# A change to a kernel

A Trainium2 kernel in raw Bass. Each change is traced through the code before it is run; then its result is given, and at the end why.

## The inputs

From the reference program:

~~~python
D_MODEL = 1024
BATCH = 1
SEQ = 256
DEPTH = 2
GRID_W = 64
CTX_LEN = 256
EPS = 1e-6
D_FF = 2816
LRU_WIDTH = 512
LRU_HEADS = 8
LRU_HEAD_DIM = LRU_WIDTH // LRU_HEADS
CONV_WIDTH = 4
CONV_LEFT = 2
RG_C = 8.0
MLP_GROUPS = 4
MLP_GROUP_DIM = 128
MLP_WIDTH = MLP_GROUPS * MLP_GROUP_DIM
CHUNK = 128
ROWS_PER_CHUNK = CHUNK // GRID_W
MIX_WIDTH = LRU_WIDTH + MLP_WIDTH
IN_PROJ_WIDTH = 2 * LRU_WIDTH + 2 * MLP_WIDTH
N_MOD = 9
kernel_name = "hybrid_rglru_chunkmlp_macaron_dit"
_drawn_inputs = setup_inputs
def setup_inputs(seed: int = 0) -> dict:
    key = jax.random.key(seed)
    ks = jax.random.split(key, 32)
    f32 = jnp.float32
    def nrm(k, shape, s):
        return jax.random.normal(k, shape, f32) * s
    def gain(k, shape):
        return 1.0 + 0.02 * jax.random.normal(k, shape, f32)
    u = jax.random.uniform(ks[20], (DEPTH, 2, LRU_WIDTH), f32, minval=0.9, maxval=0.999)
    a0 = u ** (1.0 / RG_C)
    lru_lambda = jnp.log(a0) - jnp.log1p(-a0)
    return {
        "x": nrm(ks[0], (BATCH, SEQ, D_MODEL), 1.0),
        "c": nrm(ks[1], (BATCH, D_MODEL), 1.0),
        "ctx": nrm(ks[2], (BATCH, CTX_LEN, D_MODEL), 1.0),
        "c_ctx": nrm(ks[3], (D_MODEL,), 1.0),
        "w_ada": nrm(ks[4], (DEPTH, D_MODEL, N_MOD * D_MODEL), 0.5 * D_MODEL ** -0.5),
        "b_ada": nrm(ks[5], (DEPTH, N_MOD * D_MODEL), 0.02),
        "ffn1_norm_g": gain(ks[6], (DEPTH, D_MODEL)),
        "ffn1_w_in": nrm(ks[7], (DEPTH, D_MODEL, 2 * D_FF), D_MODEL ** -0.5),
        "ffn1_w_out": nrm(ks[8], (DEPTH, D_FF, D_MODEL), D_FF ** -0.5),
        "mix_norm_g": gain(ks[9], (DEPTH, D_MODEL)),
        "w_in_mix": nrm(ks[10], (DEPTH, D_MODEL, IN_PROJ_WIDTH), D_MODEL ** -0.5),
        "lru_conv_w": nrm(ks[11], (DEPTH, CONV_WIDTH, LRU_WIDTH), CONV_WIDTH ** -0.5),
        "lru_conv_b": nrm(ks[12], (DEPTH, LRU_WIDTH), 0.02),
        "lru_w_r": nrm(ks[13], (DEPTH, 2, LRU_HEADS, LRU_HEAD_DIM, LRU_HEAD_DIM), LRU_HEAD_DIM ** -0.5),
        "lru_b_r": nrm(ks[14], (DEPTH, 2, LRU_WIDTH), 0.02),
        "lru_w_i": nrm(ks[15], (DEPTH, 2, LRU_HEADS, LRU_HEAD_DIM, LRU_HEAD_DIM), LRU_HEAD_DIM ** -0.5),
        "lru_b_i": nrm(ks[16], (DEPTH, 2, LRU_WIDTH), 0.02),
        "lru_lambda": lru_lambda,
        "sgu_norm_g": gain(ks[17], (DEPTH, MLP_WIDTH)),
        "sgu_w": nrm(ks[18], (DEPTH, MLP_GROUPS, CHUNK, CHUNK), CHUNK ** -0.5),
        "sgu_b": nrm(ks[19], (DEPTH, MLP_GROUPS, CHUNK), 0.02),
        "w_out_mix": nrm(ks[21], (DEPTH, MIX_WIDTH, D_MODEL), MIX_WIDTH ** -0.5),
        "ffn2_norm_g": gain(ks[22], (DEPTH, D_MODEL)),
        "ffn2_w_in": nrm(ks[23], (DEPTH, D_MODEL, 2 * D_FF), D_MODEL ** -0.5),
        "ffn2_w_out": nrm(ks[24], (DEPTH, D_FF, D_MODEL), D_FF ** -0.5),
        "final_norm_g": gain(ks[25], (D_MODEL,)),
    }
def setup_inputs(seed=0):
    import zlib
    import numpy as np
    out = dict(_drawn_inputs(seed))
    spreads = {}
    factors = {'ffn1_norm_g': 8.0,
     'mix_norm_g': 3.915,
     'lru_b_r': 37.353,
     'lru_b_i': 32.555,
     'sgu_norm_g': 8.0,
     'sgu_b': 8.0,
     'ffn2_norm_g': 8.0,
     'final_norm_g': 7.949,
     'lru_conv_b': 3.174}
    for name, (base, spread) in spreads.items():
        noise = np.random.default_rng([zlib.crc32(name.encode()), seed]).standard_normal(out[name].shape)
        drawn = base * np.exp(spread * noise) if base else spread * noise
        out[name] = __import__('jax').numpy.asarray(drawn.astype(out[name].dtype))
    for name, factor in factors.items():
        out[name] = (out[name] * factor).astype(out[name].dtype)
    return out
~~~

## The kernel

This version passes the check below. Parts that the changes do not touch are left out, as marked.

~~~python
from contextlib import ExitStack
import numpy as np
import concourse.bass as bass
from concourse import mybir
F32 = mybir.dt.float32
F32R = mybir.dt.float32r
ACT = mybir.ActivationFunctionType
ALU = mybir.AluOpType
AX_X = mybir.AxisListType.X
P = 128
D = 1024
KD = D // P
SEQ = 256
T = 512
DFF = 2816
KF = DFF // P
DEPTH = 2
LT = 4
NMOD = 9
EPS = 1e-6
RING = 4
SLOT = 8 * P
UP_SLOTS = 2 * KF
DOWN_SLOTS = 24
IN_SLOTS = 16
OUT_SLOTS = 8
LAYER_SLOTS = 2 * (UP_SLOTS + DOWN_SLOTS) + IN_SLOTS + OUT_SLOTS
SLOTS = DEPTH * LAYER_SLOTS
# ... lines 29 to 37 stand in the diff
ADA_RING = 2
LAT0 = 112
# ... lines 40 to 48 left out
def schedule():
    at, slot, mod, ring, ffn, tile = {}, 0, 0, 0, 0, 0
# ... lines 51 to 59 stand in the diff
                at[l, "out"] = dict(slot=slot, tile=tile)
                slot += OUT_SLOTS
            else:
                f = int(part[3])
                mods = RING_MODS[l, f]
# ... lines 65 to 68 left out
                at[l, "down", f] = dict(slot=slot, ffn=ffn, tile=tile)
# ... lines 70 to 74 left out
AT = schedule()
def build(nc, x_t, params, head_w, ada_w, weights, gate_w, sgu_w, sgu_b, out):
    with ExitStack() as ctx:
        def sb(name, shape, dt=F32, scope=ctx):
            return scope.enter_context(nc.sbuf_tensor(name, shape, dt))
        def sem(name):
            return ctx.enter_context(nc.semaphore(name))
        res = sb("res", [P, KD, T])
        with ExitStack() as ada_scope:
            ada_z = sb("ada_z", [P, KD, SLOT], F32, ada_scope)
        z_hi = sb("z_hi", [P, KD, T], F32R)
        z_lo = sb("z_lo", [P, KD, T], F32R)
        raw = sb("raw", [P, RING, SLOT])
        w_hi = sb("w_hi", [P, RING, SLOT], F32R)
        w_lo = sb("w_lo", [P, RING, SLOT], F32R)
# ... lines 90 to 93 left out
        scr = sb("scr", [P, 3, T])
        mods = sb("mods", [P, DEPTH * NMOD * KD, 2])
        n_gain = sb("n_gain", [P, DEPTH * 3, KD, 2])
        n_shift = sb("n_shift", [P, DEPTH * 3, KD, 2])
# ... lines 98 to 100 left out
        ident = sb("ident", [P, P])
        ones = sb("ones", [P, P])
        lam_t = sb("lam_t", [P, 6, DEPTH * 2 * LT])
        half_b = sb("half_b", [P, 2, DEPTH * 2 * LT])
        tok = sb("tok", [P, 4])
        tokr = sb("tokr", [P, 4])
        mhalf = sb("mhalf", [P, 4])
# ... lines 108 to 132 left out
        bank = [ctx.enter_context(nc.psum_tensor(f"bank{i}", [P, 512], F32)) for i in range(8)]
        pa, po, p_ada, p_misc = bank[0:4], bank[4:6], bank[6], bank[7]
# ... lines 135 to 137 left out
        hi_ready, lo_ready, slot_done = sem("hi_ready"), sem("lo_ready"), sem("slot_done")
        pre_in = [sem(f"pre_in{i}") for i in range(4)]
        acc_done, acc_read, pre_done = sem("acc_done"), sem("acc_read"), sem("pre_done")
        turned, mods_ready = sem("turned"), sem("mods_ready")
        head_in = [sem(f"head_in{i}") for i in range(KD)]
        head_sum, head_mm, head_turned = sem("head_sum"), sem("head_mm"), sem("head_turned")
        par_in, x_in, out_done, mix_in = sem("par_in"), sem("x_in"), sem("out_done"), sem("mix_in")
        const_ready, cvec_ready = sem("const_ready"), sem("cvec_ready")
        prepped, pool_chain, dve_chain, act_chain = sem("prepped"), sem("pool_chain"), sem("dve_chain"), sem("act_chain")
# ... lines 147 to 156 stand in the diff
        gelu_ready, vvar_ready, vrstd_ready = sem("gelu_ready"), sem("vvar_ready"), sem("vrstd_ready")
        vn_ready, spatial_mm, zz_ready = sem("vn_ready"), sem("spatial_mm"), sem("zz_ready")
        y_ready, y_hi_ready, y_lo_ready = sem("y_ready"), sem("y_hi_ready"), sem("y_lo_ready")
        lam_ready, bd_zero, pad_zero = sem("lam_ready"), sem("bd_zero"), sem("pad_zero")
        block = ctx.enter_context(nc.Block())
        def moving(w, lo=0, n=None):
            at = lo + (LAT0 if w == SEQ else 0)
            return slice(at, at + (w if n is None else n))
        HID0 = 2
        ACC0 = 1
        MODS0 = 1
        HID_LO0 = 1
        def dft(n):
            return SEQ if n >= 5 else T
        def gate_banks(l, u):
# ... lines 172 to 177 stand in the diff
                if isinstance(s, int) and s >= SLOTS:
                    return
                if not isinstance(s, int) or s >= RING:
                    sp.wait_ge(lo_ready, s - (RING - 1))
                src = weights[s] if isinstance(s, int) else weights[bass.ds(s, 1)].rearrange("a p n -> p (a n)")
                sp.dma_start(raw[:, r, :], src).then_inc(raw_in[r], 16)
            def piece(mod, p, r):
                u = mod * KD + 2 * (p % 4) + r
                c = slice((p // 4) * HALF, (p // 4 + 1) * HALF)
                src = ada_w[u, :, c] if isinstance(u, int) else ada_w[bass.ds(u, 1), :, c].rearrange("a p n -> p (a n)")
                sp.dma_start(ada_raw[:, r, :], src).then_inc(ada_in[r], 16)
            def piece_dma(at, i, p):
                if p < KD - 1:
                    mod = at["mod"] + i
                elif isinstance(i, int) and i == at["mods"] - 1:
# ... lines 193 to 195 left out
                    mod = nxt[0]["mod"]
                else:
                    mod = at["mod"] + i + 1
                for r in range(2):
                    sp.wait_ge(acc_done, ((at["ring"] + i) * KD + p) * 4 + 2 * r + 2)
                    piece(mod, (p + 1) % KD, r)
# ... lines 202 to 207 stand in the diff
                def body(i):
                    for q in range(4):
# ... lines 210 to 235 left out
            for l in range(DEPTH):
                for f in range(2):
                    up, down = AT[l, "up", f], AT[l, "down", f]
# ... lines 239 to 254 left out
                    if f == 0:
                        sp.wait_ge(slot_done, down["slot"] + DOWN_SLOTS)
                        for a in range(2):
                            sp.dma_start(bd[64 * a:64 * a + 64, :, 64 * a:64 * a + 64], gate_w[l, a]).then_inc(mix_in, 16)
                        sp.dma_start(ws[:], sgu_w[l]).then_inc(mix_in, 16)
                        sp.dma_start(bs[:], sgu_b[l].partition_broadcast(P)).then_inc(mix_in, 16)
                        body = stage(AT[l, "in"]["slot"])
                        run(body, IN_SLOTS // 4, 0)
                        sp.wait_ge(slot_done, AT[l, "out"]["slot"])
                        for i in range(2):
# ... lines 265 to 280 stand in the diff
                    m = pe.matmul(dst[32 * j:32 * j + 32, 0:256], c_cols[:, k, :], w[:, :, j, :],
                                  start=(k == 0), stop=(k == KD - 1), tile_position=(0, 32 * j))
                return m
            def ring_sum(at, i, h):
                if h == 0:
                    pe.wait_ge(mods_ready, MODS0 + at["mod"] + i)
                pe.wait_ge(acc_done, ((at["ring"] + i) * 2 + h + 1) * 16)
                w = ada_acc.rearrange("p s (b j i) -> p s b j i", b=4, j=4)
                for s in range(2):
                    for j in range(4):
                        m = pe.matmul(p_ada[32 * j:32 * j + 32, h * P:(h + 1) * P], sel[:, s, :], w[:, s, :, j, :],
# ... lines 292 to 333 stand in the diff
                pe.wait_ge(head_in[b], 16)
                w = ada_head[:, b, :].rearrange("p (k m j i) -> p k m j i", k=KD, m=2, j=4)
                for k in range(KD):
                    for j in range(4):
# ... lines 338 to 353 stand in the diff
                at = AT[l, "up", f]
                n = 3 * l + 2 * f
                w = dft(n)
                def slot(i, p):
# ... lines 358 to 360 left out
                    if q % 2 == 0:
                        pe.wait_ge(hid_ready, HID0 - 1 + j2)
# ... lines 363 to 369 stand in the diff
                    slot(0, p)
                if at["mods"]:
# ... lines 372 to 397 left out
            def in_stage(l):
                at = AT[l, "in"]
                n = 3 * l + 1
                wl = SEQ if l == DEPTH - 1 else T
                sets = 2 if wl == SEQ else 1
                pe.wait_ge(hid_ready, HID0 + KF * (2 * l + 1))
                first_slots(n, at["slot"], x_bank[0:SIDE])
                for q in range(SIDE, IN_SLOTS):
# ... lines 406 to 412 stand in the diff
                        pe.wait_ge(copy_ready, 8 * l + t + 3)
                    if q == 12:
                        pe.wait_ge(vn_ready, l + 1)
                    w = T if kind == 0 else wl
# ... lines 417 to 425 left out
                    else:
                        dst = {0: x_bank, 2: (po * 2), 3: pa}[kind][t]
                        for k in range(KD):
                            m = product(dst[:, 0:w], k, q % 4, z_hi[:, k, 0:w], z_lo[:, k, 0:w], k == 0, k == KD - 1)
                    m.then_inc(slot_done, 1)
                    if GATE_LAG <= q < GATE_LAG + 8:
                        u = q - GATE_LAG
                        t_, d_ = u // 2, u % 2
                        pe.wait_ge(xc_ready, 4 * l + t_ + 1)
# ... lines 435 to 441 stand in the diff
                            m = pe.matmul(dst[:], bd[:, kind_ * 8 + d_ * 4 + t_, :], xc[:, t_, :], start=True, stop=True)
                        m.then_inc(gate_mm, 1)
                    if q >= 12:
# ... lines 445 to 449 left out
                        dst = (p_ada, p_misc)[g % 2]
# ... lines 451 to 454 left out
            def out_stage(l):
# ... lines 456 to 466 left out
                for k in range(KD):
                    pe.wait_ge(y_lo_ready, KD * l + k + 1)
                    for q in range(2):
                        m = product(po[q][:, 0:w], k, q, y_hi[:, k, moving(w)], y_lo[:, k, moving(w)], k == 0, k == KD - 1)
                        if k == KD - 1:
                            m.then_inc(slot_done, 1)
                for q in range(2, 4):
                    slot(0, q)
                for q in range(4):
# ... lines 476 to 482 stand in the diff
                down_stage(l, 0)
                norm(3 * l + 1)
                in_stage(l)
                out_stage(l)
                norm(3 * l + 2)
# ... lines 488 to 491 left out
        def _(act):
            def split_hi(s, r):
# ... lines 494 to 497 left out
                act.activation(w_hi[:, r, :], raw[:, r, :], ACT.Copy).then_inc(hi_ready, 1)
            def hi_in_loop(base, i, per, q):
                r = q % RING
                act.wait_ge(raw_in[r], 16 * ((base + q) // RING + 2) + i * (16 * per // RING))
# ... lines 502 to 530 stand in the diff
                w = dft(3 * l + 2 * f)
                with act.Fori(0, UP_SLOTS // 4) as i:
                    for q in range(4):
                        j = at["ffn"] * KF + i * 2 + q // 2
                        act.wait_ge(slot_done, at["slot"] + 1 + i * 4 + q)
                        if q % 2 == 0:
                            hi_in_loop(at["slot"], i, 4, q)
                            act.activation(scr[:, q // 2, 0:w], pa[q][:, 0:w], ACT.Silu).then_inc(silu_ready, 1)
                        else:
                            hi_in_loop(at["slot"], i, 4, q)
                            act.wait_ge(hid_ready, HID0 + 1 + j)
                            act.activation(h_hi[:, bass.ds(i * 2 + q // 2, 1), moving(w)].rearrange("p a n -> p (a n)"),
                                           scr[:, 2, 0:w], ACT.Copy).then_inc(hid_hi_ready, 1)
            def down_stage(l, f):
# ... lines 545 to 552 stand in the diff
                wl = SEQ if l == DEPTH - 1 else T
                ns = wl // SEQ
                for q in range(IN_SLOTS):
                    act.wait_ge(slot_done, at["slot"] + q + 1)
# ... lines 557 to 597 left out
                    for k in {14: (0, 1), 15: range(2, KD)}.get(q, ()):
                        act.wait_ge(y_ready, 8 * l + k + 1)
                        src = y_lru if k < 4 else y_sgu
                        act.activation(y_hi[:, k, moving(wl)], src[:, k % 4, 0:wl], ACT.Copy).then_inc(y_hi_ready, 1)
            def out_stage(l):
# ... lines 603 to 610 stand in the diff
            act.activation(lam_t[:, 1, :], lam_t[:, 0, :], ACT.Exp, scale=-1.0).then_inc(lam_ready, 1)
            act.activation(c_cols[:, :, 0:2], par[:, C_CVEC:C_CVEC + 2 * KD].rearrange("p (k s) -> p k s", s=2),
# ... lines 613 to 630 left out
        def _(dve):
# ... lines 632 to 636 left out
            def split_lo(s, r):
                if isinstance(s, int) and s >= SLOTS:
                    return
                dve.wait_ge(hi_ready, s + 1)
                dve.tensor_tensor(w_lo[:, r, :], raw[:, r, :], w_hi[:, r, :].bitcast(F32), ALU.subtract).then_inc(lo_ready, 1)
            def ada_turn(mod):
                dve.wait_ge(mods_ready, MODS0 + mod)
                dve.transpose(ada_turned.rearrange("p b r -> p (b r)"), p_ada[:, 0:256]).then_inc(turned, 1)
                dve.wait_ge(turned, mod + 1)
# ... lines 646 to 652 stand in the diff
                    dve.wait_ge(prepped, 6 * l + 2 * norm_i + 1)
                for s in range(streams(w)):
# ... lines 655 to 664 stand in the diff
                        if d > 1:
                            dve.wait_ge(head_sum, d - 1)
# ... lines 667 to 708 stand in the diff
                                  (p_ada, p_misc)[b % 2][:, 0:64]).then_inc(head_turned, 1)
                    dve.wait_ge(head_turned, b + 1)
                    def bias(m):
                        c = C_BADA + m * KD + b
                        return par[:, c:c + 1].to_broadcast([P, 2])
# ... lines 714 to 717 left out
                    if b == KD - 1:
                        m.then_inc(mods_ready, MODS0)
                        dve.wait_ge(mods_ready, MODS0)
                    else:
                        link(m)
# ... lines 723 to 740 stand in the diff
                def slot(i, p):
                    q = p % 4
                    s = at["slot"] + i * 4 + p
                    dve.wait_ge(slot_done, s + 1)
# ... lines 745 to 786 left out
            def down_stage(l, f):
                at = AT[l, "down", f]
                w = dft(3 * l + 2 * f)
                for q in range(DOWN_SLOTS):
# ... lines 791 to 797 stand in the diff
                    dve.wait_ge(pad_zero, l + 1)
                o = xc[:, t, :].rearrange("p (s n) -> p s n", s=2)
                c = C_CONV + l * 5 * LT + t
                link(dve.tensor_scalar(o, xpad[:, t % 2, :, 0:SEQ], par[:, c:c + 1], par[:, c + 4 * LT:c + 4 * LT + 1],
# ... lines 802 to 832 left out
            def spatial_gate(l, g, wl):
                m4 = wl // P
                dve.wait_ge(spatial_mm, 4 * l + g + 1)
                src = (p_ada, p_misc)[g % 2][:, 0:wl].rearrange("p (m j) -> p m j", j=P)
# ... lines 837 to 856 left out
            def in_stage(l):
# ... lines 858 to 860 left out
                for q in range(IN_SLOTS):
# ... lines 862 to 906 left out
                    if q == 15:
# ... lines 908 to 916 left out
                        split_lo(s, q % 4)
            def out_stage(l):
                at = AT[l, "out"]
                w = SEQ if l == DEPTH - 1 else T
# ... lines 921 to 927 stand in the diff
                dve.tensor_tensor(lam_t[:, 0, :], lam_t[:, 0, :], lam, ALU.max).then_inc(lam_ready, 1)
                dve.wait_ge(lam_ready, 2)
                link(dve.tensor_scalar(lam_t[:, 2, :], lam_t[:, 1, :], 2.0, None, ALU.add))
# ... lines 931 to 962 left out
        def _(pool):
# ... lines 964 to 971 left out
            def prep_norm(l, i):
# ... lines 973 to 980 left out
                pool.tensor_tensor(n_gain[:, n, :, :], n_gain[:, n, :, :],
                                   par[:, g:g + KD].unsqueeze(2).to_broadcast([P, KD, 2]), ALU.mult).then_inc(prepped, 1)
            def prep_gate(l, i):
                n = 3 * l + i
                at = ADA_ORDER.index((l, 3 * i + 2))
                pool.wait_ge(mods_ready, MODS0 + at + 1)
                a = at * KD
                link(pool.tensor_tensor(gates[:, n, :, :], mods[:, a:a + KD, :], bias_of(l, 3 * i + 2), ALU.add))
                pool.tensor_scalar(gates[:, n, :, :], gates[:, n, :, :], 1.0 if i == 1 else 0.5, None,
# ... lines 990 to 1011 stand in the diff
                link(pool.tensor_scalar(tok[:, 0:m4], bn2[:, 0:m4, 1], EPS, None, ALU.add))
                pool.tensor_tensor(tokr[:, 0:m4], tok[:, 0:m4], mhalf[:, 0:m4], ALU.pow).then_inc(vrstd_ready, 1)
            def zero_blocks(l):
                pool.wait_ge(slot_done, AT[l, "in"]["slot"])
                pool.memset(xpad[:, :, :, 0:2], 0.0)
                pool.memset(xpad[:, :, :, 2 + SEQ:3 + SEQ], 0.0).then_inc(pad_zero, 1)
# ... lines 1018 to 1044 left out
def _weight_stream(w_in, w_out, w_in_mix, w_out_mix):
# ... lines 1046 to 1049 left out
    for f in range(2):
        up = w_in[f].reshape(KD, P, 2, KF, P).transpose(3, 2, 1, 0, 4).reshape(UP_SLOTS, P, SLOT)
        down = np.zeros((KD, P, 24, P), w_out[f].dtype)
        down[:, :, :KF] = w_out[f].reshape(KF, P, KD, P).transpose(2, 1, 0, 3)
        down = down.reshape(KD, P, 3, SLOT).transpose(0, 2, 1, 3).reshape(DOWN_SLOTS, P, SLOT)
# ... lines 1055 to 1094 left out
~~~

## The check

Each version is built for the chip and then run in the instruction-level simulator with its race detector on. The run must end, and the outputs must be finite and agree with the reference within bounds. A version can fail by a data race, a semaphore race, a deadlock, NaN or inf, wrong values, a read of memory that it has not written, or a refusal by the build. The simulator fills memory that was never written with NaN and refuses most reads of bytes that still belong to an earlier tile.

## Change 1, to the kernel above

~~~diff
--- before.py
+++ after.py
@@ -29,9 +29,11 @@
 ADA_ORDER = [(0, 2), (0, 3), (0, 4), (0, 6), (0, 7), (0, 5), (0, 8), (1, 0), (1, 1), (1, 3),
              (1, 2), (1, 4), (1, 6), (1, 7), (1, 5), (1, 8)]
 assert sorted(ADA_ORDER) == [(l, m) for l in range(DEPTH) for m in range(NMOD)][2:]
-RING_MODS = {(0, 0): 5, (0, 1): 3, (1, 0): 3, (1, 1): 0}
+RING_MODS = {(0, 0): 5, (0, 1): 5, (1, 0): 5, (1, 1): 0}
+GAP_NORMS = (1,)
 GATE_LAG = 2
 SIDE = 2
+UP_SIDE = 3
 HEAD_SIDE = 4
 MIX_HI_DVE = range(6, 10)
 HALF = D // 2
@@ -51,9 +53,8 @@
     for l in range(DEPTH):
         for i, part in enumerate(("ffn0", "mix", "ffn1")):
             n = 3 * l + i
-            if n:
-                at["norm", n] = dict(mod=mod)
-                mod += 1
+            at["norm", n] = dict(mod=mod, gap=n in GAP_NORMS)
+            mod += n in GAP_NORMS
             if part == "mix":
                 at[l, "in"] = dict(slot=slot)
                 slot += IN_SLOTS
@@ -147,10 +148,11 @@
         silu_ready, hid_ready = sem("silu_ready"), sem("hid_ready")
         hid_hi_ready, hid_lo_ready = sem("hid_hi_ready"), sem("hid_lo_ready")
         res_ready, sq_ready, sqsum_ready = sem("res_ready"), sem("sq_ready"), sem("sqsum_ready")
+        res_lat_ready, sq_lat_ready = sem("res_lat_ready"), sem("sq_lat_ready")
         ss_done, var_ready, rstd_ready = sem("ss_done"), sem("var_ready"), sem("rstd_ready")
-        diag_ready, bcast_done = sem("diag_ready"), sem("bcast_done")
+        bcast_done = sem("bcast_done")
         zt_ready, z_hi_ready, z_full_ready = sem("zt_ready"), sem("z_hi_ready"), sem("z_full_ready")
-        z_ready = [sem("z_even_ready"), sem("z_odd_ready")]
+        z_head_ready, z_even_ready, z_odd_ready = sem("z_head_ready"), sem("z_even_ready"), sem("z_odd_ready")
         copy_ready, xc_ready, gate_mm = sem("copy_ready"), sem("xc_ready"), sem("gate_mm")
         ti_ready, exp_ready = sem("ti_ready"), sem("exp_ready")
         sqrt_ready, scan_ready = sem("sqrt_ready"), sem("scan_ready")
@@ -172,6 +174,18 @@
             return pa[2:4] if l == DEPTH - 1 and u % 2 else [p_ada, p_misc]
         def streams(width):
             return 1 if width == SEQ else 2
+        def halves(n):
+            return sum(streams(dft(i)) for i in range(n))
+        def gaps(n):
+            return sum(i <= n for i in GAP_NORMS)
+        def pieces(n):
+            both = streams(dft(n)) == 2
+            head = [(0, 0), (1, 0), (0, 1), (1, 1)] if n and both else []
+            return head + [(k, s) for k in range(KD) for s in range(1 + both) if (k, s) not in head]
+        def z_piece(n, k, s):
+            return KD * halves(n) + pieces(n).index((k, s)) + 1
+        def bcast_bank(n, s):
+            return p_misc if n and s else po[1]
         @block.sync
         def _(sp):
             def slot_dma(s, r):
@@ -202,6 +216,8 @@
             def pre_dma(n, pairs):
                 for i in pairs:
                     u = AT["norm", n]["mod"] * KD + 2 * i
+                    if not AT["norm", n]["gap"]:
+                        return
                     sp.dma_start(ada_z[:, 2 * i:2 * i + 2, :],
                                  ada_w[u:u + 2].rearrange("a p n -> p a n")).then_inc(pre_in[i], 16)
             def stage(base):
@@ -265,16 +281,16 @@
                             pre_dma(3 * l + 2, (2 * i, 2 * i + 1))
                             body(IN_SLOTS // 4 + i)
             for k in range(0, KD, 2):
-                sp.wait_ge(zt_ready, 6 * KD + k + 2)
+                sp.wait_ge(zt_ready, KD * halves(3 * DEPTH) + k + 2)
                 sp.dma_start(out[:, k:k + 2, :], res[:, k:k + 2, 0:SEQ]).then_inc(out_done, 16)
             sp.wait_ge(out_done, 16 * KD // 2)
         @block.tensor
         def _(pe):
             def product(bank_ap, blk, r, rhs_hi, rhs_lo, start, stop):
                 c = slice(blk * P, (blk + 1) * P)
-                pe.matmul(bank_ap, w_hi[:, r, c], rhs_hi, start=start, stop=False)
-                pe.matmul(bank_ap, w_hi[:, r, c], rhs_lo, start=False, stop=False)
-                return pe.matmul(bank_ap, w_lo[:, r, c], rhs_hi, start=False, stop=stop)
+                pe.matmul(bank_ap, w_hi[:, r, c], rhs_hi, start=start, stop=False, skip_group_check=True)
+                pe.matmul(bank_ap, w_hi[:, r, c], rhs_lo, start=False, stop=False, skip_group_check=True)
+                return pe.matmul(bank_ap, w_lo[:, r, c], rhs_hi, start=False, stop=stop, skip_group_check=True)
             def ada_unit(dst, data, k):
                 w = data.rearrange("p (b j i) -> p b j i", b=KD, j=4)
                 for j in range(4):
@@ -292,42 +308,67 @@
                                       start=(s == 0), stop=(s == 1), tile_position=(0, 32 * j))
                 m.then_inc(acc_read, 1)
             def gap_unit(n, k):
-                if n == 3 * DEPTH:
-                    return
                 if k == 0:
                     pe.wait_ge(mods_ready, MODS0 + AT["norm", n]["mod"])
                 if k % 2 == 0:
-                    pe.wait_ge(pre_in[k // 2], 16 * n)
+                    pe.wait_ge(pre_in[k // 2], 16 * gaps(n))
                 m = ada_unit(p_ada, ada_z[:, k, :], k)
                 if k == KD - 1:
                     m.then_inc(pre_done, 1)
+            def sums(dst, src, s, start, stop):
+                for j in range(2):
+                    m = 2 * s + j
+                    mm = pe.matmul(dst[:, j:j + 1], scr[:, src, m * P:(m + 1) * P], ones[:, 0:1],
+                                   start=start and j == 0, stop=stop, skip_group_check=True)
+                return mm
+            def spread(dst, s):
+                for j in range(2):
+                    m = 2 * s + j
+                    mm = pe.matmul(dst[:, m * P:(m + 1) * P], tokr[:, m:m + 1].to_broadcast([P, P]), ident[:],
+                                   start=True, stop=True)
+                return mm
+            def head_norm():
+                pe.wait_ge(const_ready, 1)
+                pe.wait_ge(head_sum, KD - 1)
+                for m in range(T // P):
+                    mm = pe.matmul(po[0][:, m:m + 1], scr[:, 2, m * P:(m + 1) * P], ones[:, 0:1],
+                                   start=(m == 0), stop=True, skip_group_check=True)
+                mm.then_inc(ss_done, 2)
+                pe.wait_ge(rstd_ready, 2)
+                spread(po[1], 0)
+                spread(po[1], 1).then_inc(bcast_done, 2)
             def norm(n):
-                w = dft(n)
-                if n == 0:
-                    pe.wait_ge(const_ready, 1)
-                if n == 0:
-                    pe.wait_ge(head_sum, KD - 1)
-                    for m in range(w // P):
-                        mm = pe.matmul(po[0][:, m:m + 1], scr[:, 2, m * P:(m + 1) * P], ones[:, 0:1],
-                                       start=(m == 0), stop=True, skip_group_check=True)
-                else:
+                both = streams(dft(n)) == 2
+                gap = AT["norm", n]["gap"] if n < 3 * DEPTH else False
+                done = halves(n)
+                if gap:
                     for k in range(0, 2):
                         gap_unit(n, k)
-                    pe.wait_ge(sqsum_ready, 6 * n)
-                    pe.wait_ge(res_ready, HID0 + KD * n)
-                    for src in (2, 1):
-                        if src == 1:
-                            pe.wait_ge(sq_ready, KD * (n + 1))
-                        for m in range(w // P):
-                            mm = pe.matmul(po[0][:, m:m + 1], scr[:, src, m * P:(m + 1) * P], ones[:, 0:1],
-                                           start=(src == 2 and m == 0), stop=(src == 1), skip_group_check=True)
-                mm.then_inc(ss_done, 1)
-                for k in range(2, 5 if n else 2):
-                    gap_unit(n, k)
-                pe.wait_ge(diag_ready, n + 1)
-                pe.matmul(po[1][:, 0:w], ones[:], scr[:, 0, 0:w], start=True, stop=True).then_inc(bcast_done, 1)
-                for k in range(5, KD if n else 5):
-                    gap_unit(n, k)
+                pe.wait_ge(sqsum_ready, 6 * n)
+                pe.wait_ge(res_ready, HID0 + KD * n - 1)
+                sums(p_misc, 2, 0, True, False)
+                if both:
+                    sums(po[0], 2, 1, True, False)
+                    pe.wait_ge(sq_lat_ready, n)
+                else:
+                    pe.wait_ge(sq_ready, KD * (n + 1))
+                sums(p_misc, 1, 0, False, True).then_inc(ss_done, 1)
+                if both:
+                    pe.wait_ge(sq_ready, KD * (n + 1))
+                    sums(po[0], 1, 1, False, True).then_inc(ss_done, 1)
+                if gap:
+                    for k in range(2, 5):
+                        gap_unit(n, k)
+                pe.wait_ge(rstd_ready, done + 1)
+                spread(bcast_bank(n, 0), 0).then_inc(bcast_done, 1)
+                if gap:
+                    for k in range(5, 7):
+                        gap_unit(n, k)
+                if both:
+                    pe.wait_ge(rstd_ready, done + 2)
+                    spread(bcast_bank(n, 1), 1).then_inc(bcast_done, 1)
+                if gap:
+                    gap_unit(n, KD - 1)
             def head_unit(b):
                 if b >= 2:
                     pe.wait_ge(head_turned, b - 1)
@@ -338,16 +379,44 @@
                         m = pe.matmul((p_ada, p_misc)[b % 2][32 * j:32 * j + 32, 0:64], c_cols[:, k, :], w[:, k, :, j, :],
                                       start=(k == 0), stop=(k == KD - 1), tile_position=(0, 32 * j))
                 m.then_inc(head_mm, 1)
+            def z_wait(n, k):
+                both = streams(dft(n)) == 2
+                if k < 2:
+                    pe.wait_ge(z_head_ready, 2 * halves(n) + (1 + both) * (k + 1))
+                elif k % 2 == 0:
+                    pe.wait_ge(z_even_ready, 3 * n + k // 2)
+                else:
+                    pe.wait_ge(z_odd_ready, 3 * n + k // 2)
             def first_slots(n, base, banks):
                 w = dft(n)
+                both = streams(w) == 2
                 for q in range(len(banks)):
                     pe.wait_ge(lo_ready, base + q + 1)
-                for k in range(KD):
-                    if n == 0 and k + 2 < KD:
-                        head_unit(k + 2)
-                    pe.wait_ge(z_ready[k % 2], KD // 2 * n + k // 2 + 1)
+                if n == 0:
+                    for k in range(KD):
+                        if k + 2 < KD:
+                            head_unit(k + 2)
+                        z_wait(n, k)
+                        for q, dst in enumerate(banks):
+                            m = product(dst[:, 0:w], k, q, z_hi[:, k, moving(w)], z_lo[:, k, moving(w)], k == 0, k == KD - 1)
+                            if k == KD - 1:
+                                m.then_inc(slot_done, 1)
+                    return
+                for i, (k, s) in enumerate(pieces(n)[0:4] if both else [(0, 0), (1, 0)]):
+                    z = moving(w, s * SEQ, SEQ)
+                    c = slice(k * P, (k + 1) * P)
+                    o = slice(s * SEQ, (s + 1) * SEQ)
+                    pe.wait_ge(z_hi_ready, z_piece(n, k, s))
                     for q, dst in enumerate(banks):
-                        m = product(dst[:, 0:w], k, q, z_hi[:, k, moving(w)], z_lo[:, k, moving(w)], k == 0, k == KD - 1)
+                        pe.matmul(dst[:, o], w_hi[:, q, c], z_hi[:, k, z], start=(i == 0), stop=False, skip_group_check=True)
+                        pe.matmul(dst[:, o], w_lo[:, q, c], z_hi[:, k, z], start=False, stop=False, skip_group_check=True)
+                    pe.wait_ge(z_head_ready, 2 * halves(n) + i + 1)
+                    for q, dst in enumerate(banks):
+                        pe.matmul(dst[:, o], w_hi[:, q, c], z_lo[:, k, z], start=False, stop=False, skip_group_check=True)
+                for k in range(2, KD):
+                    z_wait(n, k)
+                    for q, dst in enumerate(banks):
+                        m = product(dst[:, 0:w], k, q, z_hi[:, k, moving(w)], z_lo[:, k, moving(w)], False, k == KD - 1)
                         if k == KD - 1:
                             m.then_inc(slot_done, 1)
             def up_stage(l, f):
@@ -363,7 +432,7 @@
                     for k in range(KD):
                         m = product(pa[q][:, 0:w], k, q, z_hi[:, k, moving(w)], z_lo[:, k, moving(w)], k == 0, k == KD - 1)
                     m.then_inc(slot_done, 1)
-                side = HEAD_SIDE if n == 0 else SIDE
+                side = HEAD_SIDE if n == 0 else UP_SIDE
                 pe.wait_ge(hid_ready, HID0 + at["ffn"] * KF)
                 first_slots(n, at["slot"], pa[0:side])
                 for p in range(side, 4):
@@ -406,7 +475,7 @@
                     pe.wait_ge(lo_ready, at["slot"] + q + 1)
                     kind, t = q // 4, q % 4
                     if q == 3:
-                        pe.wait_ge(zt_ready, KD * (n + 1))
+                        pe.wait_ge(zt_ready, KD * halves(n + 1))
                     if q == 4:
                         pe.wait_ge(copy_ready, 8 * l + 2)
                     if kind == 2:
@@ -435,7 +504,7 @@
                         if u == 0:
                             pe.wait_ge(mix_in, 64 * (l + 1))
                             pe.wait_ge(bd_zero, l + 1)
-                            pe.wait_ge(mods_ready, MODS0 + AT["norm", n]["mod"] + 1)
+                            pe.wait_ge(mods_ready, MODS0 + AT["norm", n]["mod"] + AT["norm", n]["gap"])
                         if u >= sets:
                             pe.wait_ge(ti_ready, 8 * l + u - sets + 1)
                         for kind_, dst in enumerate(gate_banks(l, u)):
@@ -476,7 +545,7 @@
                     slot(1, q)
             pe.wait_ge(cvec_ready, 1)
             head_unit(0)
-            norm(0)
+            head_norm()
             head_unit(1)
             for l in range(DEPTH):
                 up_stage(l, 0)
@@ -502,29 +571,33 @@
                 act.activation(w_hi[:, r, :], raw[:, r, :], ACT.Copy).then_inc(hi_ready, 1)
             def square(d, n):
                 w = dft(n)
+                if n and d >= 3:
+                    act.wait_ge(sqsum_ready, 6 * (n - 1) + d - 2)
+                if n and d == KD - 1 and streams(w) == 2:
+                    act.wait_ge(res_lat_ready, n)
+                    act.activation(scr[:, 1, 0:SEQ], res[:, d, 0:SEQ], ACT.Square).then_inc(sq_lat_ready, 1)
+                    act.wait_ge(res_ready, HID0 + KD * (n - 1) + d + 1)
+                    act.activation(scr[:, 1, SEQ:T], res[:, d, SEQ:T], ACT.Square).then_inc(sq_ready, 1)
+                    return
                 if n:
                     act.wait_ge(res_ready, HID0 + KD * (n - 1) + d + 1)
-                if n and d >= 3:
-                    act.wait_ge(sqsum_ready, 6 * (n - 1) + d - 2)
                 dst = head_sq[:, d, :] if n == 0 else scr[:, 2 if d == 0 else d % 2, 0:w]
                 act.activation(dst, res[:, d, 0:w], ACT.Square).then_inc(sq_ready, 1)
             def norm(n):
                 if n == 3 * DEPTH:
                     return
                 w = dft(n)
-                for k in range(KD):
-                    act.wait_ge(zt_ready, KD * n + k + 1)
-                    for s in range(streams(w)):
-                        c = slice(s * SEQ, (s + 1) * SEQ)
-                        m = act.activation(z_hi[:, k, moving(w, s * SEQ, SEQ)], scr[:, k % 3, c], ACT.Identity,
-                                           bias=n_shift[:, n, k, s:s + 1])
-                    m.then_inc(z_hi_ready, 1)
-                    if k % 2 and n:
-                        act.wait_ge(z_hi_ready, KD * n + k + 1)
-                        for s in range(streams(w)):
-                            c = slice(s * SEQ, (s + 1) * SEQ)
+                for k, s in pieces(n):
+                    act.wait_ge(zt_ready, z_piece(n, k, s))
+                    c = slice(s * SEQ, (s + 1) * SEQ)
+                    act.activation(z_hi[:, k, moving(w, s * SEQ, SEQ)], scr[:, k % 3, c], ACT.Identity,
+                                   bias=n_shift[:, n, k, s:s + 1]).then_inc(z_hi_ready, 1)
+                    if n and k >= 2 and k % 2 and s == streams(w) - 1:
+                        act.wait_ge(z_hi_ready, z_piece(n, k, s))
+                        for s_ in range(streams(w)):
+                            c = slice(s_ * SEQ, (s_ + 1) * SEQ)
                             m = act.activation(scr[:, k % 3, c], scr[:, k % 3, c], ACT.Identity,
-                                               bias=n_shift[:, n, k, s:s + 1])
+                                               bias=n_shift[:, n, k, s_:s_ + 1])
                         m.then_inc(z_full_ready, 1)
             def up_stage(l, f):
                 at = AT[l, "up", f]
@@ -545,8 +618,10 @@
                 at = AT[l, "down", f]
                 for q in range(DOWN_SLOTS):
                     act.wait_ge(slot_done, at["slot"] + q + 1)
+                    if q == DOWN_SLOTS - 1:
+                        square(KD - 1, 3 * l + 2 * f + 1)
                     split_hi(at["slot"] + q + 4, q % 4)
-                    if q % 3 == 2:
+                    if q % 3 == 2 and q < DOWN_SLOTS - 1:
                         square(q // 3, 3 * l + 2 * f + 1)
             def in_stage(l):
                 at = AT[l, "in"]
@@ -603,8 +678,11 @@
                 at = AT[l, "out"]
                 for q in range(OUT_SLOTS):
                     act.wait_ge(slot_done, at["slot"] + q + 1)
+                    if q == OUT_SLOTS - 1:
+                        square(q, 3 * l + 2)
                     split_hi(at["slot"] + q + 4, q % 4)
-                    square(q, 3 * l + 2)
+                    if q < OUT_SLOTS - 1:
+                        square(q, 3 * l + 2)
             act.wait_ge(par_in, 16)
             act.wait_ge(const_ready, 1)
             act.wait_ge(lam_ready, 1)
@@ -646,7 +724,7 @@
                 dst = mods[:, mod * KD:mod * KD + KD, :] if isinstance(mod, int) else mods[:, bass.ds(mod * KD, KD), :]
                 dve.tensor_copy(dst, ada_turned[:, :, 0:2]).then_inc(mods_ready, 1)
             def gap_turn(n):
-                dve.wait_ge(pre_done, n)
+                dve.wait_ge(pre_done, gaps(n))
                 ada_turn(AT["norm", n]["mod"])
             def residual(l, norm_i, d, w, tile):
                 if d == 0:
@@ -655,10 +733,11 @@
                     c = slice(s * SEQ, (s + 1) * SEQ)
                     m = dve.scalar_tensor_tensor(res[:, d, c], po[d % 2][:, c], gates[:, 3 * l + norm_i, d, s:s + 1],
                                                  res[:, d, c], ALU.mult, ALU.add)
+                    if d == KD - 1 and s == 0 and streams(w) == 2:
+                        m.then_inc(res_lat_ready, 1)
                 m.then_inc(res_ready, 1)
             def norm(n):
                 w = dft(n)
-                m4 = w // P
                 if n == 0:
                     for d in range(1, KD):
                         dve.wait_ge(sq_ready, d + 1)
@@ -667,42 +746,50 @@
                         dve.tensor_tensor(scr[:, 2, :], head_sq[:, 0, :] if d == 1 else scr[:, 2, :], head_sq[:, d, :],
                                           ALU.add).then_inc(head_sum, 1)
                     split_lo(0, 0)
-                dve.wait_ge(ss_done, n + 1)
-                dve.tensor_scalar(tok[:, 0:m4], po[0][:, 0:m4], 1.0 / D, EPS, ALU.mult, ALU.add).then_inc(var_ready, 1)
-                if n == 0:
-                    split_lo(1, 1)
-                dve.wait_ge(rstd_ready, n + 1)
-                dve.tensor_tensor(scr[:, 0, 0:w].rearrange("p (m j) -> p m j", j=P),
-                                  ident[:].unsqueeze(1).to_broadcast([P, m4, P]),
-                                  tokr[:, 0:m4].unsqueeze(2).to_broadcast([P, m4, P]), ALU.mult).then_inc(diag_ready, 1)
-                if n == 0:
-                    split_lo(2, 2)
-                    split_lo(3, 3)
-                dve.wait_ge(bcast_done, n + 1)
+                    dve.wait_ge(ss_done, 2)
+                    dve.tensor_scalar(tok[:, 0:4], po[0][:, 0:4], 1.0 / D, EPS, ALU.mult, ALU.add).then_inc(var_ready, 2)
+                    for s in range(1, 4):
+                        split_lo(s, s)
+                for s in range(streams(w) if n else 0):
+                    dve.wait_ge(ss_done, halves(n) + s + 1)
+                    dve.tensor_scalar(tok[:, 2 * s:2 * s + 2], (p_misc, po[0])[s][:, 0:2], 1.0 / D, EPS,
+                                      ALU.mult, ALU.add).then_inc(var_ready, 1)
+                if n:
+                    split_lo(AT[(n - 1) // 3, "out"]["slot"] + OUT_SLOTS + 3 if n % 3 == 2 else
+                             AT[(n - 1) // 3, "down", (n - 1) % 3 // 2]["slot"] + DOWN_SLOTS + 3, 3)
                 if 0 < n < 3 * DEPTH:
                     dve.wait_ge(prepped, 2 * n)
                 if n == 3 * DEPTH:
+                    dve.wait_ge(bcast_done, halves(n) + 1)
                     for k in range(KD):
                         g = C_GAIN + n * KD + k
                         dve.scalar_tensor_tensor(res[:, k, 0:w], res[:, k, 0:w], par[:, g:g + 1], po[1][:, 0:w],
                                                  ALU.mult, ALU.mult).then_inc(zt_ready, 1)
                     return
-                def scaled(k):
-                    if k >= 3:
-                        dve.wait_ge(z_ready[(k - 3) % 2], KD // 2 * n + (k - 3) // 2 + 1)
+                def scaled(k, s):
+                    if s == 0 and k in (3, 4):
+                        both = streams(w) == 2
+                        row_0 = (3 if n else 2) if both else 1
+                        dve.wait_ge(z_head_ready, 2 * halves(n) + (row_0 if k == 3 else 2 + 2 * both))
+                    if s == 0 and k > 4:
+                        dve.wait_ge(z_odd_ready if k == 6 else z_even_ready, 3 * n + (k - 3) // 2)
+                    c = slice(s * SEQ, (s + 1) * SEQ)
+                    dve.wait_ge(bcast_done, halves(n) + (s + 1 if n else 2))
+                    dve.scalar_tensor_tensor(scr[:, k % 3, c], res[:, k, c], n_gain[:, n, k, s:s + 1],
+                                             bcast_bank(n, s)[:, c], ALU.mult, ALU.mult).then_inc(zt_ready, 1)
+                def z_low(k, s):
+                    dve.wait_ge(z_hi_ready, z_piece(n, k, s))
+                    c = slice(s * SEQ, (s + 1) * SEQ)
+                    z = moving(w, s * SEQ, SEQ)
+                    m = dve.scalar_tensor_tensor(z_lo[:, k, z], scr[:, k % 3, c], n_shift[:, n, k, s:s + 1],
+                                                 z_hi[:, k, z].bitcast(F32), ALU.add, ALU.subtract)
+                    if k < 2:
+                        m.then_inc(z_head_ready, 1)
+                    elif s == streams(w) - 1:
+                        m.then_inc(z_odd_ready if k % 2 else z_even_ready, 1)
+                def row(make, k):
                     for s in range(streams(w)):
-                        c = slice(s * SEQ, (s + 1) * SEQ)
-                        m = dve.scalar_tensor_tensor(scr[:, k % 3, c], res[:, k, c], n_gain[:, n, k, s:s + 1],
-                                                     po[1][:, c], ALU.mult, ALU.mult)
-                    m.then_inc(zt_ready, 1)
-                def z_low(k):
-                    dve.wait_ge(z_hi_ready, KD * n + k + 1)
-                    for s in range(streams(w)):
-                        c = slice(s * SEQ, (s + 1) * SEQ)
-                        z = moving(w, s * SEQ, SEQ)
-                        m = dve.scalar_tensor_tensor(z_lo[:, k, z], scr[:, k % 3, c], n_shift[:, n, k, s:s + 1],
-                                                     z_hi[:, k, z].bitcast(F32), ALU.add, ALU.subtract)
-                    m.then_inc(z_ready[k % 2], 1)
+                        make(k, s)
                 def head_turn(b):
                     dve.wait_ge(head_mm, b + 1)
                     dve.transpose(ada_turned[:, 0:2, :].rearrange("p b r -> p (b r)"),
@@ -723,18 +810,31 @@
                 if n == 0:
                     for k in range(KD):
                         head_turn(k)
-                        scaled(k)
-                        z_low(k)
+                        row(scaled, k)
+                        row(z_low, k)
                     return
-                scaled(0)
-                for k in range(0, KD, 2):
-                    scaled(k + 1)
-                    if k == 0:
-                        dve.wait_ge(pre_done, n)
-                    z_low(k)
-                    if k + 2 < KD:
-                        scaled(k + 2)
-                gap_turn(n)
+                scaled(0, 0)
+                scaled(1, 0)
+                if AT["norm", n]["gap"]:
+                    dve.wait_ge(pre_done, gaps(n))
+                z_low(0, 0)
+                if streams(w) == 2:
+                    scaled(0, 1)
+                    z_low(1, 0)
+                    scaled(1, 1)
+                    z_low(0, 1)
+                row(scaled, 2)
+                z_low(1, streams(w) - 1)
+                row(scaled, 3)
+                row(z_low, 2)
+                row(scaled, 4)
+                row(scaled, 5)
+                row(z_low, 4)
+                row(scaled, 6)
+                row(scaled, 7)
+                row(z_low, 6)
+                if AT["norm", n]["gap"]:
+                    gap_turn(n)
             def up_stage(l, f):
                 at = AT[l, "up", f]
                 w = dft(3 * l + 2 * f)
@@ -791,7 +891,8 @@
                     dve.wait_ge(slot_done, at["slot"] + q + 1)
                     if q % 3 == 2:
                         residual(l, 2 * f, q // 3, w, at["tile"])
-                    split_lo(at["slot"] + q + 4, q % 4)
+                    if q < DOWN_SLOTS - 1:
+                        split_lo(at["slot"] + q + 4, q % 4)
             def conv(l, t):
                 dve.wait_ge(copy_ready, 8 * l + t + 1)
                 if t == 0:
@@ -921,7 +1022,8 @@
                 for q in range(OUT_SLOTS):
                     dve.wait_ge(slot_done, at["slot"] + q + 1)
                     residual(l, 1, q, w, at["tile"])
-                    split_lo(at["slot"] + q + 4, q % 4)
+                    if q < OUT_SLOTS - 1:
+                        split_lo(at["slot"] + q + 4, q % 4)
             def softplus():
                 lam = par[:, C_LAM:C_LAM + DEPTH * 2 * LT]
                 link(dve.tensor_scalar(lam_t[:, 0, :], lam, -1.0, None, ALU.mult))
@@ -990,22 +1092,27 @@
                                    ALU.mult).then_inc(prepped, 1)
             def norm(n):
                 w = dft(n)
-                m4 = w // P
                 for d in range(1, 7 if n else 1):
                     pool.wait_ge(sq_ready, KD * n + d + 1)
                     if d > 1:
                         pool.wait_ge(sqsum_ready, 6 * (n - 1) + d - 1)
                     pool.tensor_tensor(scr[:, 2, 0:w], scr[:, 2, 0:w], scr[:, d % 2, 0:w], ALU.add).then_inc(sqsum_ready, 1)
-                pool.wait_ge(var_ready, n + 1)
-                pool.tensor_tensor(tokr[:, 0:m4], tok[:, 0:m4], mhalf[:, 0:m4], ALU.pow).then_inc(rstd_ready, 1)
-                if n in (0, 3 * DEPTH):
+                if n == 0:
+                    pool.wait_ge(var_ready, 2)
+                    pool.tensor_tensor(tokr[:, 0:4], tok[:, 0:4], mhalf[:, 0:4], ALU.pow).then_inc(rstd_ready, 2)
                     return
-                if n:
-                    pool.wait_ge(pre_done, n)
-                for k in range(1, KD, 2):
-                    pool.wait_ge(z_full_ready, KD // 2 * (n - 1) + k // 2 + 1)
+                for s in range(streams(w)):
+                    m = slice(2 * s, 2 * s + 2)
+                    pool.wait_ge(var_ready, halves(n) + s + 1)
+                    pool.tensor_tensor(tokr[:, m], tok[:, m], mhalf[:, m], ALU.pow).then_inc(rstd_ready, 1)
+                if n == 3 * DEPTH:
+                    return
+                if AT["norm", n]["gap"]:
+                    pool.wait_ge(pre_done, gaps(n))
+                for k in range(3, KD, 2):
+                    pool.wait_ge(z_full_ready, 3 * (n - 1) + k // 2)
                     pool.tensor_tensor(z_lo[:, k, moving(w)], scr[:, k % 3, 0:w], z_hi[:, k, moving(w)].bitcast(F32),
-                                       ALU.subtract).then_inc(z_ready[1], 1)
+                                       ALU.subtract).then_inc(z_odd_ready, 1)
             def in_stage(l):
                 m4 = (SEQ if l == DEPTH - 1 else T) // P
                 pool.wait_ge(vvar_ready, l + 1)
~~~

### Trace

1. The hunks, in order.
 - `RING_MODS` becomes 5/5/5/0. `GAP_NORMS = (1,)` and `UP_SIDE = 3` are new.
 - `schedule` gives norms 0 to 5 an entry each, and of the norms only norm 1 advances `mod`.
 - Semaphores: `res_lat_ready`, `sq_lat_ready`, `z_head_ready`, `z_even_ready` and `z_odd_ready` are added. `diag_ready` and `z_ready` go.
 - Helpers: `halves`, `gaps`, `pieces`, `z_piece`, `bcast_bank`.
 - SP: `pre_dma` returns on gapless norms, and the output wait counts halves.
 - PE: `product` skips the group check. `sums`, `spread` and `head_norm` are new, `norm` works per half on `p_misc`, `po[0]`, `po[1]`, and `first_slots` runs the head in pieces.
 - ACT: the last square is split, `norm` goes by piece, and the last split moves after the square.
 - DVE: `residual` signals its first half. Variance, scaling and `z_low` go per half, and the last `split_lo` moves into `norm`.
 - Pool: power per half, and odd `z_lo` from k=3.

2. Modulation indices. Ring (0,0) takes 0..4, norm 1 takes 5, ring (0,1) takes 6..10, ring (1,0) takes 11..15. The total is 16, the length of `ADA_ORDER`. Norm 2 needs (0,6),(0,7) = 3,4; norm 3 needs 7,8; norm 4 needs 9,11; norm 5 needs 12,13. All are made in an earlier up stage. Gates: (0,5)=5 by the gap, (0,8)=6 and (1,2)=10 in ring (0,1), 14 and 15 in ring (1,0).

3. Does Pool reach `prep_gate(0,2)` too early? It now waits for `MODS0+7`, made in up (0,1), formerly in norm 2's gap. The Pool call order is left out. Gate 0 already had to come from the ring in up (0,0), so that form works there; the call for gate 2 cannot be checked.

4. `mods_ready` counts. The head leaves 1. In ring (0,1), i=0, the wait is 1+6=7, reached after mods 0..5. `in_stage(0)` waits 1+5+1=7. `in_stage(1)` waits 1+16+0=17, the final value. These meet.

5. Storage under `ada_z`. It lies in a scope closed before `z_hi` and `z_lo` are allocated, so its 32 KiB may be their 16+16 KiB. `z_hi` would cover units 0..3. PE issues units 0..4 before `spread(..., 0)`, and matmuls complete in program order, so `bcast_done` covers them. `z_lo` covers units 4..7; DVE's `dve.wait_ge(pre_done, gaps(n))` precedes `z_low(0, 0)` and Pool has the same wait. Unit 7 needs only `rstd_ready`, which no `z_low` feeds, so no cycle forms. Later norms load nothing there.

6. Half counts. `halves` is 0,2,4,6,8,10,11,12 for n=0..7. `ss_done`, `var_ready`, `rstd_ready` and `bcast_done` each gain 2 in the head, 2 for n=1..4, 1 for n=5 and 6. At n=5 DVE waits 11, at n=6 it waits 12: reached. `zt_ready` gains 16 for each of n=0..4, then 8: 88, and SP waits 88+k+2.

7. The last square. For n=1..4 the preceding `residual` has two streams: `out_stage(0)` uses T, and `down_stage(1,0)` uses `dft(3)`=T. So `res_lat_ready` is n when ACT waits for n. For n=5 and 6 both sides are single. ACT overwrites `scr[:, 1]` after `sqsum_ready` 6(n-1)+5, when Pool has added d=5. `sq_ready` still gains 8 per norm.

8. PE sums. `res_ready >= HID0+KD*n-1` means d=6 is finished, which frees `po[0]`. `po[1]` is read by d=7; its overwrite follows `sq_ready >= KD*(n+1)`, which requires the full residual. In `p_misc` only the first column has start; the second finds cleared bits and overwrites, then the `scr[:, 1]` matmuls add to both. That matches the bit rule in the Trainium skill's "PSUM — Partial Sum Buffer".

9. Could `spread` into `p_misc` race the variance read? It waits `rstd_ready` done+2, and Pool's second power follows DVE's second variance, after the first has been read and used. DVE meanwhile reads `po[1]`, another bank. The product is sum over p of `tokr[p,m]*ident[p,j]`, hence `tokr[j,m]` on every row: the correct broadcast. Both operands are fp32 in SBUF.

10. Piece order. `pieces(n)` for n=1..4 is (0,0),(1,0),(0,1),(1,1), then rows. DVE scales in exactly this order; ACT walks the same list; `z_low` signals (0,0),(1,0),(0,1),(1,1). For n=0 and n=5 the list is row order and so are the calls. `z_head_ready` gains 4,4,4,4,4,2, matching `2 * halves(n)`.

11. Reuse of `scr`. k=3 overwrites row 0: it waits 3 head signals (2 when n=0, 1 when single), the one for (0,1). k=4 waits 4 or 2. k=5 waits even+1 (k=2), k=6 waits odd+1 (Pool's k=3), k=7 waits even+2 (k=4). The first writes: `scaled(1, 0)` touches half 0 of `scr[:, 1]`, read before `ss_done` +1; half 1 waits `bcast_done` +2, after the second sums.

12. Two engines increment `z_odd_ready`. DVE does k=3,5,7 at n=0; Pool does it later, behind `z_full_ready` of n=1, which depends on norm 1's scaling, after all norm 0 increments. `z_full_ready` counts 3(n-1)+1..3 on both sides. No wait can be met by a different increment.

13. `first_slots`. Piece 0 has start=True and clears the bank's bits; half 1 at i=2 has start=False and overwrites cleared columns; rows k>=2 add at full width. Each piece gets `w_hi*z_hi`, `w_lo*z_hi`, `w_hi*z_lo`. At n=5 only two pieces run, at offset 112. The third bank `pa[2]` is covered at n=3 by `hid_ready >= HID0 + at["ffn"]*KF`, at n=2 and n=5 by the waits on `y_lo_ready` in `out_stage`, and n=0 already used four.

14. The moved split. After down, DVE calls `split_lo(slot+27, 3)`; for n=2 and 5 it is out slot+11. At n=6 it returns. ACT's matching `split_hi` follows only the square, whose inputs precede it. SP's load wait is fed later, but nothing before it needs that slot. No cycle.

15. `p_misc` is now read until `scaled(7, 1)`; the first gate matmul writes it at q=2, ahead of the q=3 `zt_ready` wait. Is that ordered? `first_slots` waited `z_odd_ready` for k=7, which follows Pool, ACT's `z_full_ready`, and `zt_ready` of the last piece. It is ordered.

16. `then_inc(..., 2)` on compute instructions: the Trainium skill's first page says compute semaphores step by 1. Whether a step of two is refused is not shown; `HID0 = 2` suggests the passing code has such increments, but its line is left out.

17. Weighing. No printed line gives a race, a bad count or a wrong sum. The riskiest new access is the write of `p_misc` by the gates after the half-1 broadcast is read, closed by `pe.wait_ge(z_odd_ready, 3 * n + k // 2)`. The residual risks are the unseen Pool call order and the increments of two. The forecast is that the version passes.

Verdict before the run: it passes the check (chance of passing: 79 in 100).

### Result

The version passed the check. It also gave the right result on a Trainium2 chip.

## Why change 1 passed

A near version failed with a data race:

~~~text
RaceCondition: Single-core race (core 0)
WRITE(scr) without proper synchronization with prior op READ(scr) which is DVE instruction #408, but this WRITE is only synchronized with DVE instructions through #407.
[cut]
~~~

From that version to this one:

~~~diff
--- before.py
+++ after.py
@@ -768,6 +768,10 @@
                     return
                 def scaled(k, s):
-                    if s == 0 and k == 6 and n:
-                        dve.wait_ge(z_odd_ready, 3 * n + 1)
+                    if s == 0 and k in (3, 4):
+                        both = streams(w) == 2
+                        row_0 = (3 if n else 2) if both else 1
+                        dve.wait_ge(z_head_ready, 2 * halves(n) + (row_0 if k == 3 else 2 + 2 * both))
+                    if s == 0 and k > 4:
+                        dve.wait_ge(z_odd_ready if k == 6 else z_even_ready, 3 * n + (k - 3) // 2)
                     c = slice(s * SEQ, (s + 1) * SEQ)
                     dve.wait_ge(bcast_done, halves(n) + (s + 1 if n else 2))
~~~

The place that could most easily have broken is the reuse of the three `scr` rows: `scaled(k, s)` overwrites `scr[:, k % 3, c]`, which the low part of k - 3 reads: `z_low(k - 3, ...)` on DVE, the same engine, except for k=6 from norm 1 on, where Pool reads it. The version waits for those reads: `z_head_ready` for k=3 and 4, `z_even_ready` for k=5 and 7, `z_odd_ready` for k=6.

The near version kept only `if s == 0 and k == 6 and n:`. From norm 1 on, with two streams, DVE issues `scaled(1, 1)`, `z_low(0, 1)`, `row(scaled, 2)`, `z_low(1, 1)`, `row(scaled, 3)`. The wait in `z_low(1, 1)` on `z_hi_ready` reaches back through ACT to `zt_ready` of `scaled(1, 1)`, but not to the next instruction, `z_low(0, 1)`. That fits a READ #408 with the WRITE ordered only through #407. The pair is likely, since the message does not name it.

Here k=3 waits `2 * halves(n) + 3`, the count that `z_low(0, 1)` brings. The rule comes from the message: queue order on DVE does not order a write after an earlier read; a wait or an explicit drain must. The Trainium skill's VectorE page states the same need only for a read after a write.

The trace in hindsight. Step 11 decided the case: it matched each overwrite of a `scr` row to its wait, with counts 3, 2 or 1 for k=3, 4 or 2 for k=4, then even+1, odd+1 and even+2. They recount correctly. It did not say that queue order alone fails, which is why, from norm 1 on, the waits for k=3, 4, 5 and 7 are needed.

Step 17 ranked the `p_misc` gate write as riskiest, while the near version broke on the `scr` rows.

Step 3 rested on the left-out Pool call order, and step 16 on a guess from `HID0 = 2`. The pass settles both: the gate preparation comes in a workable order, and compute increments of two are accepted by the build and simulator and worked on the chip.

To carry over. When a DVE sequence is reordered around rotating scratch rows, find for each overwrite the last read of that row, on the same engine too, and check that a semaphore wait reaches that very instruction and not merely the one before it.
